# A change to a kernel

A Trainium2 kernel in Tile for eight cores. Each change is traced through the code before it is run; then its result is given, and at the end why.

## The inputs

From the reference program:

~~~python
D_MODEL = 1024
BATCH = 1
SEQ = 512
DEPTH = 1
DEC_BATCH = 1
DEC_SEQ = 256
PAST_LEN = 128
D_MIX = D_MODEL
D_ATT = D_MIX // 2
D_CONV = D_MIX - D_ATT
ATT_HEAD_DIM = 64
N_ATT_HEADS = D_ATT // (2 * ATT_HEAD_DIM)
N_MAPS = 2 * N_ATT_HEADS
V_HEAD_DIM = 2 * ATT_HEAD_DIM
CONV_WIDTH = 3
D_IN = 3 * D_ATT + 3 * D_CONV
Q_BLOCK = 128
NUM_BUCKETS = 32
MAX_DISTANCE = 128
N_GROUPS = 4
EXPERTS_PER_GROUP = 4
N_EXPERTS = N_GROUPS * EXPERTS_PER_GROUP
TOP_K_IN_GROUP = 2
D_EXPERT = 256
PLE_DIM = 256
EPS = 1e-6
kernel_name = "hymba_diffattn_shortconv_hmoe_encoder"
_drawn_inputs = setup_float32
def setup_float32(seed: int = 0) -> dict:
    key = jax.random.key(0)
    ks = jax.random.split(key, 26)
    f32 = jnp.float32
    nrm = lambda k, shape, s: jax.random.normal(k, shape, f32) * s
    gain = lambda k, shape: 1.0 + 0.02 * jax.random.normal(k, shape, f32)
    return {
        "x_prompt": nrm(ks[0], (BATCH, SEQ, D_MODEL), 1.0),
        "x_sample": nrm(ks[1], (DEC_BATCH, DEC_SEQ, D_MODEL), 1.0),
        "p_prompt": nrm(ks[2], (DEPTH, BATCH, SEQ, PLE_DIM), 1.0),
        "p_sample": nrm(ks[3], (DEPTH, DEC_BATCH, DEC_SEQ, PLE_DIM), 1.0),
        "norm_mix": gain(ks[4], (DEPTH, D_MODEL)),
        "w_in": nrm(ks[5], (DEPTH, D_MODEL, D_IN), D_MODEL ** -0.5),
        "q_norm": gain(ks[6], (DEPTH, ATT_HEAD_DIM)),
        "k_norm": gain(ks[7], (DEPTH, ATT_HEAD_DIM)),
        "lambda_q1": nrm(ks[8], (DEPTH, ATT_HEAD_DIM), 0.1),
        "lambda_k1": nrm(ks[9], (DEPTH, ATT_HEAD_DIM), 0.1),
        "lambda_q2": nrm(ks[10], (DEPTH, ATT_HEAD_DIM), 0.1),
        "lambda_k2": nrm(ks[11], (DEPTH, ATT_HEAD_DIM), 0.1),
        "attn_sub_norm": gain(ks[12], (DEPTH, V_HEAD_DIM)),
        "conv_w": nrm(ks[13], (DEPTH, CONV_WIDTH, D_CONV), CONV_WIDTH ** -0.5),
        "w_out": nrm(ks[14], (DEPTH, D_MIX, D_MODEL), D_MIX ** -0.5),
        "rel_bias": nrm(ks[15], (NUM_BUCKETS, N_MAPS), 0.1),
        "norm_ffn": gain(ks[16], (DEPTH, D_MODEL)),
        "w_group": nrm(ks[17], (DEPTH, D_MODEL, N_GROUPS), D_MODEL ** -0.5),
        "b_group": nrm(ks[18], (DEPTH, N_GROUPS), 0.01),
        "w_erouter": nrm(ks[19], (DEPTH, D_MODEL, N_EXPERTS), D_MODEL ** -0.5),
        "b_erouter": nrm(ks[20], (DEPTH, N_EXPERTS), 0.01),
        "w_gate_up": nrm(ks[21], (DEPTH, N_EXPERTS, D_MODEL, 2 * D_EXPERT), D_MODEL ** -0.5),
        "w_down": nrm(ks[22], (DEPTH, N_EXPERTS, D_EXPERT, D_MODEL), D_EXPERT ** -0.5),
        "w_ple_proj": nrm(ks[23], (DEPTH, PLE_DIM, D_MODEL), PLE_DIM ** -0.5),
        "w_ple_gate": nrm(ks[24], (DEPTH, D_MODEL, D_MODEL), D_MODEL ** -0.5),
        "ple_norm": gain(ks[25], (DEPTH, D_MODEL)),
    }
def setup_float32(seed=0):
    import zlib
    import numpy as np
    out = dict(_drawn_inputs(seed))
    spreads = {}
    factors = {'q_norm': 3.594,
     'k_norm': 2.901,
     'lambda_k1': 8.0,
     'lambda_q2': 8.0,
     'attn_sub_norm': 4.706,
     'norm_ffn': 2.847,
     'b_group': 6.245,
     'b_erouter': 5.25,
     'ple_norm': 7.369}
    for name, (base, spread) in spreads.items():
        noise = np.random.default_rng([zlib.crc32(name.encode()), seed]).standard_normal(out[name].shape)
        drawn = base * np.exp(spread * noise) if base else spread * noise
        out[name] = __import__('jax').numpy.asarray(drawn.astype(out[name].dtype))
    for name, factor in factors.items():
        out[name] = (out[name] * factor).astype(out[name].dtype)
    return out
def setup_inputs():
    return {k: jnp.asarray(v).astype(jnp.bfloat16) for k, v in setup_float32(0).items()}
~~~

## The kernel

This version passes the check below. Parts that the changes do not touch are left out, as marked.

~~~python
import numpy as np
import ml_dtypes
from concourse import mybir, bass
from concourse.libnrt import get_dma_mask_from_physical, logical_to_physical_core_id, PhysicalAddress
from concourse.kernels.custom_comms.operand import DstId, remote_transfer
F32 = mybir.dt.float32
BF = mybir.dt.bfloat16
FR = mybir.dt.float32r
I32 = mybir.dt.int32
ALU = mybir.AluOpType
ACT = mybir.ActivationFunctionType
AX = mybir.AxisListType
GROUP = [list(range(8))]
# ... lines 14 to 35 left out
def _consts():
    ident = np.eye(128)
    anti = np.eye(128)[::-1]
    blk = np.kron(np.eye(2), np.ones((64, 64))) / 64.0
    full = np.ones((128, 128)) / 128.0
    tri = np.triu(np.ones((128, 128)), 1)
    ones = np.ones((128, 128))
    iota1 = np.tile(np.arange(1, 129)[None, :], (128, 1))
    return np.concatenate([ident, anti, blk, full, tri, ones, iota1], axis=1).astype(ml_dtypes.bfloat16)
def p2p(tc, cc, sem, plan, post=None):
    for arm in tc.SwitchCoreId([mybir.EngineType.Pool], n=128):
        me = arm.logical % 8
        base = arm.logical - me
        ps = arm.pa.phys
        jobs = []
        for dr, dst, src, ne in plan(me):
            pd = logical_to_physical_core_id(base + dr, arm.node_id_4, trn_type="TRN2")
            jobs.append((get_dma_mask_from_physical(ps, pd), pd, dst, src, ne))
        jobs.sort(key=lambda j: bin(j[0]).count("1"))
        narrow = 0xFFFF
        for j in jobs:
            narrow &= j[0]
        taken, tr = 0, []
        for mask, pd, dst, src, ne in jobs:
            es = [e for e in range(16) if (mask & ~taken) >> e & 1]
            if mask == 0xFFFF and narrow != 0xFFFF:
                es.sort(key=lambda e: narrow >> e & 1)
            assert len(es) >= ne
            m = sum(1 << e for e in es[:ne])
            taken |= m
            pa = PhysicalAddress.from_phys(pd)
            tr.append(remote_transfer(dst_ids=[DstId(rid=pa.rid, pnc=pa.pnc)], dma_engine_mask=m,
                                      remote_sem=sem.sem, src=src, dst=dst))
# ... lines 69 to 74 stand in the diff
    onehot_d = nc.inline_tensor(_bucket_onehot(), name="k_onehot")
    msk = np.zeros((2, 128, 2), np.float32)
    msk[0, :, 1] = 1.0
    msk[1, :, 0] = 1.0
    msk_d = nc.inline_tensor(msk, name="k_halo")
    td = nc.dram_tensor("bias_line", [2, 1280], BF)
    pid = nc.sync.partition_id()
    s = pid % 2
    p = pid // 2
    with (
        tc.sbuf_pool(name="wts", bufs=1) as W,
        tc.sbuf_pool(name="sb", bufs=1) as B,
        tc.sbuf_pool(name="tmp", bufs=2) as TP,
        tc.psum_pool(name="ps", bufs=1) as PS,
    ):
        epst = W.tile([128, 1], F32, name="epst")
        nc.vector.memset(epst[:], EPS)
        warm = W.tile([128, 2], F32, name="warm")
        nc.vector.memset(warm[:], 1.0)
        def table(func):
            nc.scalar.activation(out=warm[:, 1:2], in_=warm[:, 0:1], func=func)
        def rsq(out, v, eps=True):
            if eps:
                nc.scalar.activation(out=out, in_=v, func=ACT.Sqrt, bias=epst[:v.shape[0], :], scale=1.0)
            else:
                nc.scalar.activation(out=out, in_=v, func=ACT.Sqrt)
            nc.vector.reciprocal(out, out)
        def acc(name="acc"):
            return PS.tile([128, 512], F32, tag="acc", bufs=4, name=name)
        def tpt(name="tpt"):
            return PS.tile([128, 1024], BF, tag="tpt", bufs=2, name=name)
        def small(name="small"):
            return PS.tile([128, 512], F32, tag="small", bufs=1, name=name)
# ... lines 108 to 117 stand in the diff
        xh = B.tile([2, 1024], BF, name="xh")
        cst = W.tile([128, 7 * 128], BF, name="cst")
        gmix = W.tile([128, 8], BF, name="gmix")
        win = W.tile([128, 6, 8, 128], BF, name="win")
        Q, K, V, BG, CG, XC = range(6)
        wv = ins["w_in"][0].rearrange("(k q) n -> q k n", q=128)
        halo = W.tile([128, 2], F32, name="halo")
        wg = W.tile([128, 8, 1024], BF, name="wg")
        oh = wg[0:32].rearrange("q k n -> q (k n)")[:, 0:1280]
        tline = wg[0:2].rearrange("q k n -> q (k n)")[:, 4096:5376]
        table(ACT.Sqrt)
        nc.scalar.dma_start(out=cst[:, 0:128], in_=consts_d[:, 0:128])
        for j in range(2):
            nc.sync.dma_start(out=xt[:, j, :], in_=xp[0, bass.ds(s * 256 + 128 * j, 128), :])
        with nc.allow_non_contiguous_dma(reason="small parameter vectors"):
            nc.scalar.dma_start(out=gmix[:], in_=ins["norm_mix"][0].rearrange("(k q) -> q k", q=128))
        nc.sync.dma_start(out=xt[:, 2, :], in_=xs[0, bass.ds(s * 128, 128), :])
        nc.sync.dma_start(out=win[:, K], in_=wv[:, :, bass.ds(p * 128 + K * 512, 128)])
        nc.sync.dma_start(out=oh[:, 0:512], in_=onehot_d[:, 256:768])
        nc.sync.dma_start(out=oh[:, 512:1024], in_=onehot_d[:, bass.ds(512 - s * 512, 512)])
        nc.sync.dma_start(out=oh[:, 1024:1280], in_=onehot_d[:, bass.ds(512 - s * 256, 256)])
        for blk_ in (Q, V, CG, XC, BG):
            nc.sync.dma_start(out=win[:, blk_], in_=wv[:, :, bass.ds(p * 128 + blk_ * 512, 128)])
# ... lines 141 to 152 left out
        with nc.allow_non_contiguous_dma(reason="small parameter vectors"):
# ... lines 154 to 159 left out
            for i, nm in enumerate(("lambda_q1", "lambda_k1", "lambda_q2", "lambda_k2")):
                gd.dma_start(out=lams[:, i, :], in_=ins[nm][0:1, :].to_broadcast([128, 64]))
        ident = cst[:, 0:128]
# ... lines 163 to 165 left out
        tri = cst[:, 512:640]
        ones = cst[:, 640:768]
        iota1 = cst[:, 768:896]
        wout = W.tile([128, 8, 1024], BF, name="wout")
# ... lines 170 to 184 left out
        for k in (4, 6, 0, 2):
            nc.sync.dma_start(out=wout[:, k:k + 2], in_=wo_v[:, k:k + 2])
        def load_mid():
            gd.tensor_copy(xres[0:1, 0:1], kvr[0:1, 0, 0:1])
# ... lines 189 to 198 left out
        def load_late():
            gd.tensor_copy(wg[0:1, 0, 0:1], call[0:1, 0, 0:1])
            wg_v = ins["w_ple_gate"][0].rearrange("(k q) n -> q k n", q=128)
            for k in range(0, 8, 2):
                nc.sync.dma_start(out=wg[:, k:k + 2], in_=wg_v[:, k:k + 2])
        def load_small():
            for w_ in (gple, wr[:, 0], gfb, brb):
                gd.tensor_copy(w_[0:1, 0:1], kvr[0:1, 0, 0:1])
            gd.memset(wr[:, :, 4:8], 0.0)
            gd.memset(brep[:], -3.0e38)
            with nc.allow_non_contiguous_dma(reason="router"):
                gd.dma_start(out=gfb[:], in_=ins["norm_ffn"][0].rearrange("(k q) -> q k", q=128))
                gd.dma_start(out=wr[:, :, 0:4], in_=ins["w_group"][0].rearrange("(k q) n -> q k n", q=128))
                gd.dma_start(out=wr[:, :, 8:24], in_=ins["w_erouter"][0].rearrange("(k q) n -> q k n", q=128))
            gd.dma_start(out=brb[:, 0:4], in_=ins["b_group"][0:1, :].to_broadcast([96, 4]))
            gd.dma_start(out=brb[:, 4:20], in_=ins["b_erouter"][0:1, :].to_broadcast([96, 16]))
            gd.dma_start(out=gple[:], in_=ins["ple_norm"][0:1, :].to_broadcast([96, 1024]))
        def router_weights():
            gd.tensor_copy(gT[:], gfb[:])
            gd.tensor_copy(brep[:, 0:4], brb[:, 0:4])
            gd.tensor_copy(brep[:, 8:24], brb[:, 4:20])
# ... lines 220 to 226 stand in the diff
            nc.vector.memset(zt[:, 0:512], 0.0)
            hhl = B.tile([128, 2, 8, 386], BF, name="hhl")
            ms = B.tile([128, 4], F32, name="ms")
            rr = B.tile([128, 4], F32, name="rr")
            id32 = W.tile([128, 128], F32, name="id32")
            nc.gpsimd.tensor_copy(id32[:], ident)
            bcol = W.tile([128, 4], F32, name="bcol")
            gcols = B.tile([128, 3], F32, name="gcols")
            cw32 = B.tile([128, 3], F32, name="cw32")
            nc.vector.memset(bcol[:], 0.0)
            nc.vector.memset(bcol[0:64, 0:1], 1.0 / 64.0)
            nc.vector.memset(bcol[64:128, 1:2], 1.0 / 64.0)
            nc.vector.memset(bcol[:, 2:3], 1.0 / 128.0)
            nc.vector.memset(ms[:, 3:4], 1.0)
            nc.vector.tensor_copy(gm32[:], gmix[:])
            gd.tensor_scalar(out=gcols[:, 0:1], in0=qg[:], scalar1=0.125, scalar2=None, op0=ALU.mult)
            gd.tensor_copy(gcols[:, 1:2], kg[:])
            gd.tensor_scalar(out=gcols[:, 2:3], in0=sg[:], scalar1=SUBSCALE, scalar2=None, op0=ALU.mult)
            gd.tensor_copy(cw32[:], cw[:])
            def square(j):
                junk = TP.tile([128, 1024], BF, name="junk", bufs=1)
# ... lines 248 to 253 left out
            def proj(o_, blk_, n, k0, k1):
                for k in range(k0, k1):
                    for l in range(2):
                        nc.tensor.matmul(o_[:, 0:n], lhsT=win[:, blk_, k, :], rhs=hhl[:, l, k, 0:n],
                                         start=k == 0 and l == 0, stop=k == 7 and l == 1)
            def xpose(k):
                t = tpt() if k % 2 else PS.tile([128, 1024], BF, tag="acc", bufs=4, name="tpa")
                for j in range(3):
                    nc.tensor.transpose(t[:, 128 * j:128 * j + 128], xt[:, j, 128 * k:128 * k + 128], ident)
                nc.scalar.activation(out=hhl[:, 0, k, 0:384], in_=t[:, 0:384], func=ACT.Copy, scale=gm32[:, k:k + 1])
                nc.vector.scalar_tensor_tensor(out=hhl[:, 1, k, 0:384], in0=t[:, 0:384], scalar=gm32[:, k:k + 1],
                                               in1=hhl[:, 0, k, 0:384], op0=ALU.mult, op1=ALU.subtract)
            def xpose_halo():
                t = tpt()
                for k in range(8):
                    nc.tensor.transpose(t[:, 2 * k:2 * k + 2], xh[:, 128 * k:128 * k + 128], ident[:2, :2])
                hf = TP.tile([128, 8, 2], F32, name="hf", bufs=1)
                nc.vector.tensor_tensor(out=hf[:], in0=t[:, 0:16].rearrange("q (k n) -> q k n", k=8),
                                        in1=gm32[:].unsqueeze(2).to_broadcast([128, 8, 2]), op=ALU.mult)
                nc.vector.tensor_copy(hhl[:, 0, :, 384:386], hf[:])
                nc.vector.tensor_tensor(out=hhl[:, 1, :, 384:386], in0=hf[:], in1=hhl[:, 0, :, 384:386],
                                        op=ALU.subtract)
            def sq_of(src, n=384):
                sq = TP.tile([128, 384], F32, name="sq")
# ... lines 278 to 285 left out
            def qk_scale(m_):
                y = TP.tile([128, 6], F32, name="y6")
                nc.vector.tensor_tensor(out=y[:], in0=m_[:, 0:6], in1=e6[:].rearrange("q j m -> q (j m)"), op=ALU.add)
                rsq(y[:], y[:], False)
                return y
            def spread(y, w, nj=3):
                o_ = small("spread")
                for j in range(nj):
                    if w == 2:
                        for m in range(2):
                            i = 2 * j + m
                            nc.tensor.matmul(o_[64 * m:64 * m + 64, 128 * j:128 * j + 128],
                                             lhsT=y[:, i:i + 1].to_broadcast([128, 64]), rhs=id32[:], start=True,
                                             stop=True)
                    else:
                        nc.tensor.matmul(o_[:, 128 * j:128 * j + 128], lhsT=y[:, j:j + 1].to_broadcast([128, 128]),
                                         rhs=id32[:], start=True, stop=True)
                return o_
            def gained(src, gcol, n=384):
                g_ = TP.tile([128, 384], F32, name="gd_")
                nc.scalar.activation(out=g_[:, 0:n], in_=src, func=ACT.Copy, scale=gcol)
                return g_
            def normed(src, sp, hi, lo):
                full = TP.tile([128, 384], F32, name="full", bufs=1)
                nc.vector.tensor_tensor(out=full[:], in0=src[:], in1=sp[:, 0:384], op=ALU.mult)
                nc.scalar.activation(out=hi, in_=full[:], func=ACT.Copy)
# ... lines 312 to 328 left out
            def bias_line(i_):
# ... lines 330 to 332 left out
                if i_ == 0:
                    nc.scalar.activation(out=tline[:, c0:c1], in_=tp_[0:2, 0:c1 - c0], func=ACT.Copy)
# ... lines 335 to 343 left out
            gd.tensor_scalar(out=e6[:], in0=ms[:, 0:3].unsqueeze(2).to_broadcast([128, 3, 2]), scalar1=EPS, scalar2=EPS,
                             op0=ALU.add, op1=ALU.mult)
# ... lines 346 to 356 left out
            def vproj(j):
                for k in range(8):
                    for l in range(2):
                        nc.tensor.matmul(vp[:, 128 * j:128 * j + 128], lhsT=hhl[:, l, k, 128 * j:128 * j + 128],
                                         rhs=win[:, V, k, :], start=k == 0 and l == 0, stop=k == 7 and l == 1)
# ... lines 362 to 370 left out
            vf = TP.tile([128, 384], F32, name="vf", tag="full", bufs=1)
            nc.vector.tensor_tensor(out=vf[:].rearrange("q (j n) -> q j n", j=3),
                                    in0=vp[:, 0:384].rearrange("q (j n) -> q j n", j=3),
                                    in1=rr[:, 0:3].unsqueeze(2).to_broadcast([128, 3, 128]), op=ALU.mult)
            nc.scalar.activation(out=kvo[:, 0, 384:768], in_=vf[:], func=ACT.Copy)
# ... lines 376 to 381 left out
            p2p(tc, cc, cc.sems[0], lambda r: [(r ^ 1, kvr[:], kvo[:], 16)])
            cc.wait_inc(cc.sems[0], 16, acquire=[kvr[:]])
# ... lines 384 to 394 left out
            nc.tensor.matmul(rbp[:, 384:386], lhsT=rr[:2, 3:4].to_broadcast([2, 128]), rhs=id32[:2, :2], start=True,
                             stop=True)
            wm_ = PS.tile([128, 512], F32, tag="otp", bufs=1, name="wm0")
            for _ in range(4):
                nc.tensor.matmul(wm_[:], lhsT=ident, rhs=cst[:, 0:512], start=True, stop=True)
            rb_ = B.tile([128, 386], F32, name="rb_")
            nc.scalar.activation(out=rb_[:], in_=rbp[:, 0:386], func=ACT.Copy)
# ... lines 402 to 407 left out
            nc.vector.tensor_reduce(out=lam[:, 0:2], in_=lj[:], axis=AX.X, op=ALU.add)
            nc.scalar.activation(out=lam[:, 0:2], in_=lam[:, 0:2], func=ACT.Exp)
            nc.vector.tensor_tensor(out=lam[:, 3:4], in0=lam[:, 1:2], in1=lam[:, 0:1], op=ALU.subtract)
            nc.vector.tensor_scalar(out=lam[:, 2:3], in0=lam[:, 3:4], scalar1=-(0.8 - 0.6), scalar2=None, op0=ALU.add)
            otp = PS.tile([128, 512], F32, tag="otp", bufs=1, name="otp")
            def scores1(j, m):
# ... lines 414 to 423 left out
                for c, kk in ((0, kvo), (half, kvr)):
# ... lines 425 to 428 left out
            def soft(j, scs):
                n = 512 if j < 2 else 256
                pr = []
                sums = TP.tile([128, 4], F32, name="sums")
                for m in range(2):
                    nmx = TP.tile([128, 1], F32, name="nmx", bufs=4)
                    nc.vector.tensor_reduce(out=nmx[:], in_=scs[m][:, 0:n], axis=AX.X, op=ALU.max, negate=True)
                    pt_ = TP.tile([128, 512], F32, name=f"pt{m}", bufs=3 - m)
                    nc.scalar.activation(out=pt_[:, 0:n], in_=scs[m][:, 0:n], func=ACT.Exp, bias=nmx[:], scale=1.0,
                                         accum_out=sums[:, m:m + 1])
                    pr.append(pt_)
                return pr, sums
            def mixed(j, pr, sums):
# ... lines 442 to 445 left out
                dg = TP.tile([128, 128], F32, name="dg", bufs=3)
                nc.scalar.activation(out=dg[:], in_=id32[:], func=ACT.Copy, scale=sums[:, 2:3])
                nc.vector.scalar_tensor_tensor(out=pr[0][:, 0:n], in0=pr[1][:, 0:n], scalar=sums[:, 3:4],
                                               in1=pr[0][:, 0:n], op0=ALU.mult, op1=ALU.add)
# ... lines 450 to 457 left out
            def trans_hi(j, at):
                n = 512 if j < 2 else 256
                ats = TP.tile([128, 2, 512], BF, name="ats", bufs=3)
                nc.scalar.activation(out=ats[:, 0, 0:n], in_=at[:, 0:n], func=ACT.Copy)
# ... lines 462 to 465 left out
            def pv(j, ats):
                nk = 4 if j < 2 else 2
                for k in range(nk):
                    src = kvo if k < nk // 2 else kvr
# ... lines 470 to 479 left out
            s0.append(scores1(0, 1))
# ... lines 481 to 504 left out
            for t_ in (1, 2):
                gd.tensor_scalar(out=cb[:], in0=yp[:, t_:t_ + 386], scalar1=cw32[:, t_:t_ + 1], scalar2=None, op0=ALU.mult)
                gd.tensor_tensor(out=ca[:], in0=ca[:], in1=cb[:], op=ALU.add)
# ... lines 508 to 522 left out
            nc.scalar.activation(out=osc[:, :, 0, :], in_=cnf[:], func=ACT.Copy)
# ... lines 524 to 526 left out
            p2p(tc, cc, cc.sems[6], lambda r: [(2 * q + r % 2, orc[:, r // 2, :], oc_v[:, q, :], 4) for q in range(4)])
            cc.wait_inc(cc.sems[6], 16, acquire=[orc[:]])
# ... lines 529 to 533 left out
            oy = TP.tile([128, 3], F32, name="oy")
# ... lines 535 to 537 left out
            def outproj(hh, a, src, first, last, qs=range(4)):
                cs = slice(512 * hh, 512 * hh + 512)
                if first:
                    nc.tensor.matmul(xps[hh][:96, :], lhsT=ident[:96, :96], rhs=xres[:, cs], start=True, stop=False)
                for q in qs:
                    for l in range(2):
                        nc.tensor.matmul(xps[hh][:96, :], lhsT=src[:, q, 96 * l:96 * l + 96],
                                         rhs=wout[:, 4 * a + q, cs], start=False, stop=last and q == 3 and l == 1)
            outproj(0, 1, orc, True, False, (0,))
# ... lines 547 to 551 left out
            nc.scalar.activation(out=osa[:, :, 0, :], in_=onf[:], func=ACT.Copy)
            nc.vector.tensor_tensor(out=osa[:, :, 1, :], in0=onf[:], in1=osa[:, :, 0, :], op=ALU.subtract)
            ov = osa[:].rearrange("q w a t -> q w (a t)")
            p2p(tc, cc, cc.sems[1], lambda r: [(2 * q + r % 2, ora[:, r // 2, :], ov[:, q, :], 4) for q in range(4)])
            cc.wait_inc(cc.sems[1], 16, acquire=[ora[:]])
            router_weights()
            outproj(0, 1, orc, False, False, (1, 2, 3))
            pT = B.tile([128, 2, 96], BF, name="pT")
            t = tpt()
            for k in range(2):
                nc.tensor.transpose(t[:, 96 * k:96 * k + 96], pe_in[:, 128 * k:128 * k + 128], ident[:96, :96])
            nc.vector.tensor_copy(pT[:], t[:, 0:192].rearrange("q (k n) -> q k n", k=2))
            outproj(1, 1, orc, True, False)
            x1f = xt[:96].rearrange("q j n -> q (j n)")[:, 0:2048].bitcast(F32)
            x1h = B.tile([96, 1024], BF, name="x1h")
            x1l = B.tile([96, 1024], BF, name="x1l")
            fin = B.tile([96, 2, 512], BF, name="fin")
            comb = B.tile([96, 8, 4], BF, name="comb")
            nc.vector.memset(comb[:, :, 3:4], 0.0)
            st = B.tile([96, 8], F32, name="st")
            x1T = B.tile([128, 2, 2, 4, 96], BF, name="x1T")
            rt = B.tile([96, 32], F32, name="rt")
            t1 = B.tile([96, 8], F32, name="t1")
            t2 = B.tile([96, 8], F32, name="t2")
            for t_ in (t1, t2):
                nc.vector.memset(t_[:], 1.0e38)
            def filler(n, name):
                wm_ = small(name)
                for _ in range(n):
# ... lines 581 to 589 stand in the diff
                                     accum_out=st[:, hh:hh + 1])
            def half_T(hh, l, src, t):
                for k in range(4):
                    c = 512 * hh + 128 * k
                    nc.tensor.transpose(t[:, 384 * l + 96 * k:384 * l + 96 * k + 96], src[:, c:c + 128],
                                        ident[:96, :96])
            def evac_hi(hh, t):
                nc.scalar.activation(out=x1T[:, hh, 0], in_=t[:, 0:384].rearrange("q (k n) -> q k n", k=4), func=ACT.Copy)
            def evac_lo(hh, t):
                nc.vector.tensor_copy(x1T[:, hh, 1], t[:, 384:768].rearrange("q (k n) -> q k n", k=4))
            lp = PS.tile([128, 512], F32, tag="otp", bufs=1, name="lp")
            def logits(hh, a_):
                for b_ in range(2 - a_):
                    for k in range(4):
                        nc.tensor.matmul(lp[:96, 0:24], lhsT=x1T[:, hh, a_, k, :], rhs=gwr[:, b_, 4 * hh + k, :],
                                         start=hh == 0 and a_ + b_ + k == 0, stop=hh == 1 and a_ == 1 and k == 3)
            outproj(0, 0, ora, False, True)
            nc.scalar.activation(out=x1h[:, 0:512], in_=xps[0][:96, :], func=ACT.Copy)
            spare(0)
            nc.vector.tensor_tensor(out=x1l[:, 0:512], in0=xps[0][:96, :], in1=x1h[:, 0:512], op=ALU.subtract)
            square_x1(0)
            nc.vector.tensor_scalar(out=st[:, 4:5], in0=st[:, 0:1], scalar1=EPS, scalar2=None, op0=ALU.add)
            outproj(1, 0, ora, False, True, (0, 1))
            th0 = tpt()
            half_T(0, 0, x1h, th0)
            evac_hi(0, th0)
            outproj(1, 0, ora, False, True, (2, 3))
            tl0 = tpt()
            half_T(0, 1, x1l, tl0)
            nc.scalar.activation(out=x1h[:, 512:1024], in_=xps[1][:96, :], func=ACT.Copy)
            spare(1)
            evac_lo(0, tl0)
            nc.vector.tensor_tensor(out=x1l[:, 512:1024], in0=xps[1][:96, :], in1=x1h[:, 512:1024], op=ALU.subtract)
            logits(0, 0)
            th1 = tpt()
            half_T(1, 0, x1h, th1)
# ... lines 626 to 639 left out
            for hh in range(2):
# ... lines 641 to 644 left out
                ep.append(e_)
            filler(12, "wm1")
            nc.vector.tensor_copy(comb[:, :, 2:3], st[:, 3:4].unsqueeze(1).to_broadcast([96, 8, 1]))
            lg = B.tile([96, 24], F32, name="lg")
            nc.vector.scalar_tensor_tensor(out=lg[:], in0=lp[:96, 0:24], scalar=st[:, 3:4], in1=brep[:], op0=ALU.mult,
                                           op1=ALU.add)
# ... lines 651 to 658 left out
                                 accum_out=rt[:, 9:10])
            el = B.tile([96, 16], F32, name="el")
            nc.vector.tensor_tensor(out=el[:].rearrange("q (g j) -> q g j", g=4),
                                    in0=lg[:, 8:24].rearrange("q (g j) -> q g j", g=4),
                                    in1=rt[:, 0:4].unsqueeze(2).to_broadcast([96, 4, 4]), op=ALU.add)
            m8 = rt[:, 16:24]
            nc.vector.max(out=m8, in_=el[:])
            nc.vector.tensor_copy(t2[:, 0:2], m8[:, 0:2])
            nc.vector.tensor_scalar(out=rt[:, 10:11], in0=m8[:, 0:1], scalar1=-1.0, scalar2=None, op0=ALU.mult)
            e16 = B.tile([96, 16], F32, name="e16")
            sel = B.tile([96, 16], F32, name="sel")
            nc.scalar.activation(out=e16[:], in_=el[:], func=ACT.Exp, bias=rt[:, 10:11], scale=1.0)
            for hh in range(2):
                junk = TP.tile([128, 1024], BF, name="junk", bufs=1)
                nc.scalar.activation(out=junk[:96, 0:512], in_=ep[hh][:96, :], func=ACT.Square, scale=1.0 / 32.0,
                                     accum_out=es_[:, hh:hh + 1])
                nc.scalar.activation(out=eh[:, 512 * hh:512 * hh + 512], in_=ep[hh][:96, :], func=ACT.Copy)
            nc.vector.match_replace(out=sel[:], in_to_replace=t2[:], in_values=el[:], imm_value=3.0e38)
            nc.vector.reciprocal(rt[:, 11:12], rt[:, 9:10])
            nc.vector.scalar_tensor_tensor(out=e16[:], in0=sel[:], scalar=2.0e38, in1=e16[:], op0=ALU.is_ge,
                                           op1=ALU.mult, accum_out=rt[:, 12:13])
# ... lines 680 to 744 stand in the diff
                    nc.vector.reciprocal(es_[:, 3:4], es_[:, 3:4])
                    gd.tensor_scalar(out=eh[:], in0=eh[:], scalar1=es_[:, 3:4], scalar2=0.5, op0=ALU.mult, op1=ALU.mult)
                    gd.tensor_tensor(out=eh[:], in0=eh[:], in1=gple[:], op=ALU.mult)
                    gd.tensor_tensor(out=x1f, in0=x1h[:], in1=x1l[:], op=ALU.add)
                for k in range(8):
                    src = gp[k // 2][:, 256 * (k % 2):256 * (k % 2) + 256]
                    if k // 2 % 2:
                        nc.vector.tensor_scalar(out=xg[:, k, :], in0=src, scalar1=gT[:, k:k + 1], scalar2=None,
                                                op0=ALU.mult)
                    else:
                        nc.scalar.activation(out=xg[:, k, :], in_=src, func=ACT.Copy, scale=gT[:, k:k + 1])
                acs = []
                for e in range(2):
                    gu = acc("gu")
                    for f in range(4):
                        for k in (0, 2, 1, 3, 4, 6, 5, 7):
                            nc.tensor.matmul(gu[:, 128 * f:128 * f + 128], lhsT=wgu[:, e, k, 128 * f:128 * f + 128],
                                             rhs=xg[:, k, CAP * e:CAP * e + CAP], start=k == 0, stop=k == 7)
                    th = TP.tile([128, 256], F32, name="th", tag="ats", bufs=3)
                    nc.scalar.activation(out=th[:], in_=gu[:, 0:256], func=ACT.Tanh, scale=0.5)
                    nc.vector.scalar_tensor_tensor(out=th[:], in0=th[:], scalar=1.0, in1=gu[:, 0:256], op0=ALU.add,
                                                   op1=ALU.mult)
                    ac = TP.tile([128, 256], BF, name="ac")
                    nc.vector.scalar_tensor_tensor(out=ac[:], in0=th[:], scalar=0.5, in1=gu[:, 256:512], op0=ALU.mult,
                                                   op1=ALU.mult)
                    acs.append(ac)
                    if e == 0 and rnd == 0:
                        count()
# ... lines 773 to 783 stand in the diff
                        for f in range(2):
                            nc.tensor.matmul(y_[:], lhsT=acs[e][:, 128 * f:128 * f + 128],
                                             rhs=wd[:, e, f, 512 * hh:512 * hh + 512], start=f == 0, stop=f == 1)
                        if e:
                            nc.vector.tensor_copy(ysb[:, e, 512 * hh:512 * hh + 512], y_[:])
# ... lines 789 to 811 stand in the diff
                tt = [PS.tile([128, 512], F32, tag=t_, bufs=1, name="sumT") for t_ in ("otp", "small")]
                zz = [acc("z0"), acc("z1")]
                x2 = win[:96, 0:2].rearrange("q b k n -> q (b k n)").bitcast(F32)
                for hh in range(2):
                    for k in range(4):
                        for i_, src in enumerate((x1h, x1l)):
                            nc.tensor.matmul(tt[hh][:, 96 * k:96 * k + 96],
                                             lhsT=src[:, 512 * hh + 128 * k:512 * hh + 128 * k + 128],
                                             rhs=ident[:96, :96], start=k + i_ == 0, stop=False)
                def total(hh):
                    cs = slice(512 * hh, 512 * hh + 512)
                    for k in range(4):
                        for r in range(8):
                            nc.tensor.matmul(tt[hh][:, 96 * k:96 * k + 96], lhsT=prcv[:, hh, r, 128 * k:128 * k + 128],
                                             rhs=ident[:96, :96], start=False, stop=k == 3 and r == 7)
                    for k in (0, 2):
                        nc.scalar.activation(out=x2T[:, hh, k:k + 2],
                                             in_=tt[hh][:, 96 * k:96 * k + 192].rearrange("q (k n) -> q k n", k=2),
                                             func=ACT.Copy)
                    for r in range(3):
                        gd.tensor_tensor(out=x1f[:, cs], in0=x1f[:, cs], in1=prcv[:, hh, r], op=ALU.add)
# ... lines 833 to 853 stand in the diff
                    nc.vector.tensor_tensor(out=fin[:, hh], in0=th2[:], in1=x2[:, cs], op=ALU.add)
                    sem = cc.sems[5 if hh == 0 else 9]
                    p2p(tc, cc, sem, lambda r: [(0, fall[:, hh, r], fin[:, hh], 16 if r < 4 else 8)],
                        post=lambda r: cc.wait_inc(sem, 96, acquire=[fall[:, hh]]) if r == 0 else None)
                for hh in range(2):
                    fv = fall[:, hh].rearrange("t (w u) d -> t w u d", u=2)
                    for u in range(2):
                        nc.sync.dma_start(out=o0[:, :, u, 512 * hh:512 * hh + 512], in_=fv[0:64, :, u, :])
                        nc.scalar.dma_start(out=o1[:, :, u, 512 * hh:512 * hh + 512], in_=fv[64:96, :, u, :])
            moe_round(0)
            nmax = nc.values_load(cnti[0:1, 0:1], min_val=0, max_val=768)
            with tc.If(nmax <= CAP, preferred_fallthrough_block=True) as fits:
                for hh in range(2):
                    scatter(0, hh)
                    send(hh)
                finish()
            with fits.Else():
                for hh in range(2):
                    scatter(0, hh)
                for rnd in range(1, 6):
                    moe_round(rnd)
# ... lines 875 to 879 left out
~~~

## The check

Each version is built for the chip and then run in the instruction-level simulator with its race detector on. The run must end, and the outputs must be finite and agree with the reference within bounds. A version can fail by a data race, a semaphore race, a deadlock, NaN or inf, wrong values, a read of memory that it has not written, or a refusal by the build. The simulator fills memory that was never written with NaN and refuses most reads of bytes that still belong to an earlier tile. Tile gives a tile its slot at its first write; tiles of one tag take their slots in the order in which the code first writes them, while other ready work may be reordered; a deadlock over slots is found when the kernel is built. The race detector takes semaphore waits and drains, with what follows from them, as order. Queue order serves between TensorE's matmuls and transposes, except in the row-tile case below; on another engine it does not order a compute instruction's write after an earlier compute instruction's read, whatever the distance. It also counts as data races, when nothing orders them, two engines on one PSUM bank and 32-partition quadrant, reads included; two matmuls from different row tiles of one tiling mode into one bank and quadrant; and two Pool instructions in which different Q7 cores both read or both write the same 16 partitions, the cores being counted from each operand's start partition. A wait on an engine's compute instruction covers its earlier compute instructions. Most reads of SBUF or PSUM bytes last written under another tensor's name are refused, padding included.

## Change 1, to the kernel above

~~~diff
--- before.py
+++ after.py
@@ -69,6 +69,14 @@
         cc.remote_dma_fused(tr)
         if post:
             post(me)
+def pieces(r):
+    out, row = [], 0
+    while row < 96:
+        t, q = divmod(96 * r + row, 128)
+        n = min(96 - row, 128 - q)
+        out.append((row, n, t, q))
+        row += n
+    return out
 def kernel(tc, ins, outs):
     nc = tc.nc
     consts_d = nc.inline_tensor(_consts(), name="k_consts")
@@ -108,10 +116,11 @@
         kvr = B.tile([128, 2, 768], BF, name="kvr")
         ora = B.tile([128, 4, 192], BF, name="ora")
         orc = B.tile([128, 4, 192], BF, name="orc")
-        hall = B.tile([96, 2, 8, 512], BF, name="hall")
-        call = B.tile([96, 8, 4], BF, name="call")
+        hb = B.tile([128, 8192], BF, name="hall")
+        hall = hb[:, 0:6144].rearrange("q (h r n) -> q h r n", h=2, r=6)
+        call = B.tile([128, 6, 4], BF, name="call")
         prcv = B.tile([96, 2, 8, 512], BF, name="prcv")
-        fall = hall
+        fall = hb[:96].rearrange("q (h r n) -> q h r n", h=2, r=8)
         xp, xs = ins["x_prompt"], ins["x_sample"]
         gd = nc.gpsimd
         xt = B.tile([128, 3, 1024], BF, name="xt")
@@ -220,7 +229,7 @@
             gd.tensor_tensor(out=wrf[:], in0=wr[:], in1=gT[:].unsqueeze(2).to_broadcast([128, 8, 24]), op=ALU.mult)
             gd.tensor_copy(gwr[:, 0], wrf[:])
             gd.tensor_tensor(out=gwr[:, 1], in0=wrf[:], in1=gwr[:, 0], op=ALU.subtract)
-        with tc.collective(replica_groups=GROUP, shared_outs=[kvr[:], ora[:], orc[:], hall[:], call[:], prcv[:]],
+        with tc.collective(replica_groups=GROUP, shared_outs=[kvr[:], ora[:], orc[:], hb[:], call[:], prcv[:]],
                            sems=10) as cc, tc.manual_schedule(engines={mybir.EngineType.PE, mybir.EngineType.Activation, mybir.EngineType.DVE, mybir.EngineType.SP}):
             gm32 = B.tile([128, 8], F32, name="gm32")
             zt = TP.tile([128, 768], BF, name="zt", tag="full", bufs=1)
@@ -581,9 +590,12 @@
                     nc.tensor.matmul(wm_[:], lhsT=ident, rhs=cst[:, 0:512], start=True, stop=True)
             def spare(hh):
                 sem = cc.sems[2 if hh == 0 else 8]
-                inc = cc.remote_dma_broadcast_einops(hall[:, hh], x1h[:, 512 * hh:512 * hh + 512], remote_sem=sem,
-                                                     repeat="R p f -> S p R f")
-                cc.wait_inc(sem, inc, acquire=[hall[:, hh]])
+                def plan(r):
+                    ps_ = pieces(r)
+                    return [(d, hall[q:q + n, hh, t], x1h[row:row + n, 512 * hh:512 * hh + 512], 2 // len(ps_))
+                            for d in range(8) for row, n, t, q in ps_]
+                p2p(tc, cc, sem, plan)
+                cc.wait_inc(sem, 16, acquire=[hall[:, hh]])
             def square_x1(hh):
                 junk = TP.tile([128, 1024], BF, name="junk", bufs=1)
                 nc.scalar.activation(out=junk[:96, 0:512], in_=xps[hh][:96, :], func=ACT.Square, scale=1.0 / 32.0,
@@ -680,65 +692,67 @@
             nc.vector.reciprocal(rt[:, 13:14], rt[:, 12:13])
             nc.vector.tensor_scalar(out=comb[:, :, 0:2], in0=e16[:].rearrange("q (w e) -> q w e", w=8), scalar1=rt[:, 13:14], scalar2=rt[:, 11:12], op0=ALU.mult,
                                     op1=ALU.mult)
-            inc = cc.remote_dma_broadcast_einops(call[:], comb[:].rearrange("q w e -> q (w e)"), remote_sem=cc.sems[3],
-                                                 rearrange="R p (S e) -> S p R e")
-            cc.wait_inc(cc.sems[3], inc, acquire=[call[:]])
+            def plan_c(r):
+                ps_ = pieces(r)
+                return [(d, call[q:q + n, t], comb[row:row + n, d], 2 // len(ps_)) for d in range(8)
+                        for row, n, t, q in ps_]
+            p2p(tc, cc, cc.sems[3], plan_c)
+            cc.wait_inc(cc.sems[3], 16, acquire=[call[:]])
             load_late()
             nc.vector.tensor_tensor(out=es_[:, 2:3], in0=es_[:, 0:1], in1=es_[:, 1:2], op=ALU.add)
             nc.scalar.activation(out=es_[:, 3:4], in_=es_[:, 2:3], func=ACT.Sqrt, bias=epst[:96, :], scale=1.0)
             table(ACT.Tanh)
-            mk = B.tile([96, 8, 2], BF, name="mk")
+            mk = B.tile([128, 6, 2], BF, name="mk")
             nc.vector.tensor_scalar(out=mk[:], in0=call[:, :, 0:2], scalar1=0.0, scalar2=None, op0=ALU.is_gt)
-            c32 = B.tile([96, 8, 4], F32, name="c32")
+            c32 = B.tile([128, 6, 4], F32, name="c32")
             nc.vector.tensor_copy(c32[:], call[:])
             pp = PS.tile([128, 512], F32, tag="otp", bufs=1, name="pp")
-            ppv = pp[:96, 0:16].rearrange("q (r e) -> q r e", r=8)
-            nc.tensor.matmul(pp[:96, 0:16], lhsT=tri[:96, :96], rhs=mk[:].rearrange("q r e -> q (r e)"), start=True,
-                             stop=False)
-            for r in range(7):
-                nc.tensor.matmul(ppv[:, r + 1:8, :], lhsT=ones[:96, :96],
-                                 rhs=mk[:, r:r + 1, :].to_broadcast([96, 7 - r, 2]), start=False, stop=r == 6)
-            pos1 = B.tile([96, 16], F32, name="pos1")
-            nc.vector.scalar_tensor_tensor(out=pos1[:], in0=pp[:96, 0:16], scalar=1.0,
+            ppv = pp[:, 0:12].rearrange("q (r e) -> q r e", r=6)
+            nc.tensor.matmul(pp[:, 0:12], lhsT=tri, rhs=mk[:].rearrange("q r e -> q (r e)"), start=True, stop=False)
+            for r in range(5):
+                nc.tensor.matmul(ppv[:, r + 1:6, :], lhsT=ones, rhs=mk[:, r:r + 1, :].to_broadcast([128, 5 - r, 2]),
+                                 start=False, stop=r == 4)
+            pos1 = B.tile([128, 12], F32, name="pos1")
+            nc.vector.scalar_tensor_tensor(out=pos1[:], in0=pp[:, 0:12], scalar=1.0,
                                            in1=mk[:].rearrange("q r e -> q (r e)"), op0=ALU.add, op1=ALU.mult)
             cnt = B.tile([1, 2], F32, name="cnt")
             cnti = B.tile([1, 1], I32, name="cnti")
             def count():
                 cntp = small("cntp")
-                for r in range(8):
-                    nc.tensor.matmul(cntp[0:1, 0:2], lhsT=ones[:96, 0:1], rhs=mk[:, r, :], start=r == 0, stop=r == 7)
+                for r in range(6):
+                    nc.tensor.matmul(cntp[0:1, 0:2], lhsT=ones[:, 0:1], rhs=mk[:, r, :], start=r == 0, stop=r == 5)
                 nc.vector.tensor_reduce(out=cnt[:, 0:1], in_=cntp[0:1, 0:2], axis=AX.X, op=ALU.max)
                 nc.vector.tensor_copy(cnti[:], cnt[:, 0:1])
-            psend = wout[:96].rearrange("q k n -> q (k n)").rearrange("q (h r n) -> q h r n", h=2, r=8)
-            pg = win[:96, 0:2].rearrange("q b k n -> q (b k n)").rearrange("q (r e c) -> q r e c", r=8, e=2)
-            pw = win[:96, 2:4].rearrange("q b k n -> q (b k n)").rearrange("q (r e c) -> q r e c", r=8, e=2)
+            psend = wout[:].rearrange("q k n -> q (k n)")[:, 0:6144].rearrange("q (h r n) -> q h r n", h=2, r=6)
+            pg = win[:, 0:2].rearrange("q b k n -> q (b k n)")[:, 0:1536].rearrange("q (r e c) -> q r e c", r=6, e=2)
+            pw = win[:, 2:4].rearrange("q b k n -> q (b k n)")[:, 0:1536].rearrange("q (r e c) -> q r e c", r=6, e=2)
             xg = hhl[:, 0].rearrange("q k n -> q (k n)")[:, 0:2048].rearrange("q (k n) -> q k n", k=8)
-            ptw = hhl[:, 1].rearrange("q k n -> q (k n)")[:, 0:1536].rearrange("q (e r n) -> q e r n", e=2, r=8)
+            ptw = hhl[:, 1].rearrange("q k n -> q (k n)")[:, 0:1536].rearrange("q (e r n) -> q e r n", e=2, r=6)
             ysb = win[:, 4:6].rearrange("q b k n -> q b (k n)")
             def moe_round(rnd):
                 if rnd == 0:
                     pos = pos1
                 else:
-                    pos = TP.tile([96, 16], F32, name="posr")
+                    pos = TP.tile([128, 12], F32, name="posr")
                     nc.vector.tensor_scalar(out=pos[:], in0=pos1[:], scalar1=-float(CAP * rnd), scalar2=None,
                                             op0=ALU.add)
-                for r in range(8):
+                for r in range(6):
                     for e in range(2):
-                        nc.vector.tensor_scalar(out=pg[:, r, e, :], in0=iota1[:96, :],
+                        nc.vector.tensor_scalar(out=pg[:, r, e, :], in0=iota1,
                                                 scalar1=pos[:, 2 * r + e:2 * r + e + 1],
                                                 scalar2=c32[:, r, 2:3], op0=ALU.is_equal, op1=ALU.mult)
                 if rnd == 0:
                     filler(4, "wm3")
                 gp = [acc("xgp") for _ in range(4)]
-                for r in range(8):
+                for r in range(6):
                     for k in range(8):
                         nc.tensor.matmul(gp[k // 2][:, 256 * (k % 2):256 * (k % 2) + 256],
                                          lhsT=hall[:, k // 4, r, 128 * (k % 4):128 * (k % 4) + 128],
                                          rhs=pg[:, r].rearrange("q e c -> q (e c)"), start=r == 0 and k % 2 == 0,
-                                         stop=r == 7 and k % 2 == 1)
-                for r in range(8):
+                                         stop=r == 5 and k % 2 == 1)
+                for r in range(6):
                     for e in range(2):
-                        nc.vector.tensor_scalar(out=pw[:, r, e, :], in0=iota1[:96, :],
+                        nc.vector.tensor_scalar(out=pw[:, r, e, :], in0=iota1,
                                                 scalar1=pos[:, 2 * r + e:2 * r + e + 1],
                                                 scalar2=c32[:, r, e:e + 1], op0=ALU.is_equal, op1=ALU.mult)
                 if rnd == 0:
@@ -773,11 +787,11 @@
                 tw = []
                 for e in range(2):
                     t_ = tpt()
-                    for r in range(8):
-                        nc.tensor.transpose(t_[:, 96 * r:96 * r + 96], pw[:, r, e, :], ident[:96, :96])
+                    for r in range(6):
+                        nc.tensor.transpose(t_[:, 128 * r:128 * r + 128], pw[:, r, e, :], ident)
                     tw.append(t_)
-                nc.scalar.activation(out=ptw[:, 0], in_=tw[0][:, 0:768].rearrange("q (r n) -> q r n", r=8), func=ACT.Copy)
-                nc.vector.tensor_copy(ptw[:, 1], tw[1][:, 0:768].rearrange("q (r n) -> q r n", r=8))
+                nc.scalar.activation(out=ptw[:, 0], in_=tw[0][:, 0:768].rearrange("q (r n) -> q r n", r=6), func=ACT.Copy)
+                nc.vector.tensor_copy(ptw[:, 1], tw[1][:, 0:768].rearrange("q (r n) -> q r n", r=6))
                 for hh in range(2):
                     for e in range(2):
                         y_ = acc("yp_")
@@ -789,23 +803,25 @@
                         else:
                             nc.scalar.activation(out=ysb[:, e, 512 * hh:512 * hh + 512], in_=y_[:], func=ACT.Copy)
             def scatter(rnd, hh):
-                for r in range(8):
+                for r in range(6):
                     o_ = acc("so")
                     for e in range(2):
-                        nc.tensor.matmul(o_[:96, :], lhsT=ptw[:, e, r, :], rhs=ysb[:, e, 512 * hh:512 * hh + 512],
+                        nc.tensor.matmul(o_[:], lhsT=ptw[:, e, r, :], rhs=ysb[:, e, 512 * hh:512 * hh + 512],
                                          start=e == 0, stop=e == 1)
                     if rnd:
-                        nc.vector.tensor_tensor(out=psend[:, hh, r], in0=o_[:96, :], in1=psend[:, hh, r], op=ALU.add)
+                        nc.vector.tensor_tensor(out=psend[:, hh, r], in0=o_[:], in1=psend[:, hh, r], op=ALU.add)
                     elif r % 2:
-                        nc.vector.tensor_copy(psend[:, hh, r], o_[:96, :])
+                        nc.vector.tensor_copy(psend[:, hh, r], o_[:])
                     else:
-                        nc.scalar.activation(out=psend[:, hh, r], in_=o_[:96, :], func=ACT.Copy)
+                        nc.scalar.activation(out=psend[:, hh, r], in_=o_[:], func=ACT.Copy)
             x2T = x1T[:].rearrange("q a b k n -> q (a b) k n")
             def send(hh):
                 sem = cc.sems[4 if hh == 0 else 7]
-                inc = cc.remote_dma_broadcast_einops(prcv[:, hh], psend[:, hh], remote_sem=sem,
-                                                     rearrange="R p S f -> S p R f")
-                cc.wait_inc(sem, inc, acquire=[prcv[:, hh]])
+                def plan(r):
+                    return [(d, prcv[row:row + n, hh, r], psend[q:q + n, hh, t], 2 // len(pieces(d)))
+                            for d in range(8) for row, n, t, q in pieces(d)]
+                p2p(tc, cc, sem, plan)
+                cc.wait_inc(sem, 16, acquire=[prcv[:, hh]])
             o0 = outs[0][0].rearrange("(u w t) d -> t w u d", u=2, w=4)
             o1 = outs[1][0].rearrange("(u w t) d -> t w u d", u=2, w=4)
             def finish():
@@ -833,21 +849,25 @@
                     nc.vector.tensor_tensor(out=x2[:, cs], in0=prcv[:, hh, 3], in1=prcv[:, hh, 4], op=ALU.add)
                     for r in range(5, 8):
                         nc.vector.tensor_tensor(out=x2[:, cs], in0=x2[:, cs], in1=prcv[:, hh, r], op=ALU.add)
-                    nc.vector.tensor_tensor(out=x2[:, cs], in0=x2[:, cs], in1=x1f[:, cs], op=ALU.add)
-                def gate(h_, hh):
-                    for k in range(4):
+                    if hh == 0:
+                        nc.vector.tensor_tensor(out=x2[:, cs], in0=x2[:, cs], in1=x1f[:, cs], op=ALU.add)
+                def gate(h_, hh, ks=range(4)):
+                    for k in ks:
                         nc.tensor.matmul(zz[h_][:96, :], lhsT=x2T[:, hh, k, :],
                                          rhs=wg[:, 4 * hh + k, 512 * h_:512 * h_ + 512], start=hh == 0 and k == 0,
                                          stop=hh == 1 and k == 3)
                 total(0)
                 gate(0, 0)
                 total(1)
-                gate(1, 0)
+                gate(1, 0, (0, 1))
                 gate(0, 1)
+                gate(1, 0, (2, 3))
                 gate(1, 1)
                 for hh in range(2):
                     cs = slice(512 * hh, 512 * hh + 512)
                     th2 = TP.tile([96, 512], F32, name="th2", tag="pt1")
+                    if hh:
+                        nc.vector.tensor_tensor(out=x2[:, cs], in0=x2[:, cs], in1=x1f[:, cs], op=ALU.add)
                     nc.scalar.activation(out=th2[:], in_=zz[hh][:96, :], func=ACT.Tanh, scale=0.5)
                     nc.vector.scalar_tensor_tensor(out=th2[:], in0=th2[:], scalar=1.0, in1=eh[:, cs], op0=ALU.add,
                                                    op1=ALU.mult)
~~~

### Trace

1. The diff in order.
 - `pieces(r)`: maps a core's 96 rows to (row, n, t, q) in 128-row tiles.
 - `hb` [128, 8192] BF named "hall"; `hall` is its first 6144 columns as (h=2, r=6, n=512); `fall` is `hb[:96]` as (2, 8, 512). `call` becomes [128, 6, 4]. `shared_outs` takes `hb[:]`.
 - `spare`: broadcast replaced by `p2p` on sems 2 and 8, wait of 16.
 - `comb` exchange: `p2p` on sem 3, wait of 16.
 - `mk`, `c32`, `pp`, `pos1`, `count`, `psend`, `pg`, `pw`, `ptw`, `posr`, gather and transposes: 8 blocks of 96 become 6 of 128. PSUM tags otp, small, acc, tpt.
 - `scatter`: 6 outputs of 128 partitions. `send`: `p2p` on sems 4 and 7, wait of 16.
 - `finish`: the `x1f` add of the second half moves later; `gate` is split by `ks`.

2. `pieces` by hand. r=0: (0, 96, 0, 0). r=1 starts at global row 96: (0, 32, 0, 96), then (32, 64, 1, 0). r=2 starts at 192: (0, 64, 1, 64), then (64, 32, 2, 0). r=3 starts at 288: (0, 96, 2, 32). r=4 at 384 repeats r=0 with t=3. r=7 starts at 672: (0, 96, 5, 32), ending at 768. The eight cores cover 6·128 = 768 rows once each, with no hole and no overlap. Piece counts are 1,2,2,1,1,2,2,1.

3. Do the semaphore counts meet the waits? The scale comes from `p2p(... [(r ^ 1, kvr[:], kvo[:], 16)])` with a wait of 16, and from the 4·16 + 4·8 = 96 of `fall`: a transfer raises the remote semaphore by its engine count. In `spare`, a sender with one piece gives each d one transfer of `2 // 1` = 2 engines; with two pieces, two transfers of 1. Each receiver gets 2 from each of 8 senders, 16. `plan_c` is the same. In `send`, core r gives d `len(pieces(d))` transfers totalling 2, and d receives 8·2 = 16. Partial completion cannot reach 16. Each of sems 2, 8, 3, 4, 7 has one use on an executed path in the printed lines, the two `send` branches being exclusive as far as line 875 on is concerned; those lines are left out.

4. Does `assert len(es) >= ne` hold? Each sender asks for 16 engines in all: 8·2 or 16·1, and in `send` 4·2 + 8·1. The plan to core 0 shows that cores 0 to 3 get 16 engines toward it and cores 4 to 7 at least 8. If four destinations have an 8-engine mask, they need 8 together and sort first. Destinations with the full mask sort `es.sort(key=lambda e: narrow >> e & 1)`, taking the other 8. If the narrow masks differ, the other three narrow destinations have taken at most 6 of 16, so an 8-wide mask still has 2. The values of the masks are the library's, but this demand matches the 4·4 of the sems[6] plan, which mixes four destinations of both halves. No failing arm follows.

5. Are the transfers legal? `x1h[row:row+n, 0:512]` to `hall[q:q+n, hh, t]`: [n, 512] on both sides. `comb[row:row+n, d]` to `call[q:q+n, t]`: [n, 4]. `psend[q:q+n, hh, t]` to `prcv[row:row+n, hh, r]`: [n, 512]. Partitions are stepped by dim 0 alone, and q + n never exceeds 128. The start partitions differ between source and destination, which is ordinary for a DMA. Engine shares divide: 96 over 2, 64 or 32 over 1.

6. Is every byte written before it is read? `hall[:, hh]` has 128·6 rows, filled by step 2, before `wait_inc` with `acquire=[hall[:, hh]]`. `call` likewise, so `mk` and `c32` see no gap on partitions 96 to 127. `load_late` reads `call[0:1, 0, 0:1]`, from core 0. All six columns groups of `psend` are written for rnd 0 by `scatter(0, hh)` before `send`. Columns 6144 to 8191 of `hb` are read only through `fall`, whose eight r-blocks are all written.

7. The overlay moved: `fall[:, 0]` is columns 0 to 4095, but `hall[:, 1]` begins at 3072. May a remote `fin` of half 0 land on `hall[:, 1]` that core 0 still reads? A remote `fin[:, 0]` follows that core's `total(0)`, which follows its wait on sem 4, which needs core 0's `psend`. Core 0's `psend` follows `ysb`, `acs`, `xg`, and `xg` is made from all four `gp` tiles, k=0..7, so both halves of `hall` have been read. In the multi-round branch, every round's gather is traced before the left-out tail, and the sends there are not visible. The writes of sem 8 into `hall[:, 1]` have also landed, as the gather waits for them. Columns 4096 to 6143 under `fall[:, 1]` follow the same chain. No unordered pair.

8. Prefix sums. `tri` strict upper gives rows q' < q of the same t. For r=0, `ones` with `mk[:, 0:1, :]` broadcast to [128, 5, 2] into `ppv[:, 1:6]`; r=2 into `ppv[:, 3:6]` with count 3; r=4 into `ppv[:, 5:6]`, `stop=r == 4`. The first matmul writes all 12 columns with start, the rest add, all K=128 and so one row tile. Global token order is 96r+row as before, so `pos1` keeps its values. `count` sums r=0..5 with lhsT [128, 1]. Maximum 768 still fits `max_val`.

9. Shapes of the overlays. `pg` and `pw`: 1536 = 6·2·128 of 2048 columns. `psend`: 6144 of 8192. `ptw`: 1536 = 2·6·128. Scalar index `2 * r + e` tops at 11 of 12. Gather: lhsT [128, 128], rhs [128, 256], `start` at r=0 with even k clears the bank, odd k at r=0 overwrites clear bits, `stop` at r=5. The PSUM skill page allows this: one clear, disjoint columns. Transposes: r=5 writes columns 640 to 767 of a 1024-column BF bank, input 128×128 with full `ident`, output dtype equal to input. Evacuation views 768 as (6, 128), matching `ptw[:, e]`.

10. `scatter`: `o_[:]` [128, 512] F32 fills one bank; six acc tiles cycle through 4 slots, each evacuated by ACT or DVE in turn. GpSimd touches none of these. After six tiles, slot order changes but each waits on the earlier evacuation; no reader lies later in PE order than the writer it frees.

11. Source reuse: `x1h`, `comb`, `psend` are read by DMAs in flight. The sent columns of `x1h` and `comb` have no later writer in the printed lines; `psend` is updated in rounds 1 to 5 in the Else arm, while the printed `send` stands in the other arm. `x2` overlays `pg` in `win`, whose reads precede `prcv` by the chain of step 7.

12. `finish`. PE order: total(0), gate(0,0), total(1), zz[1] k=0,1, gate(0,1), zz[1] k=2,3, gate(1,1). For zz[1] `start` is met at hh=0, k=0 only and `stop` last; all 8 k are issued for each bank. zz[0] and zz[1] are separate acc tiles. The moved `x2 += x1f` for half 1 stands in the hh=1 pass, before `in1=x2[:, cs]`. Could DVE waiting there on Pool deadlock? Pool's half-1 `x1f` adds need only `prcv[:, 1]`; should Pool instead do the half-0 `fin` exchange first, that needs only this core's `fin[:, 0]`, which DVE has already finished. No cycle.

13. Space: `hb` is 16 KiB per partition, as the old `hall`; the other tiles shrink or keep their padded size.

14. Weighing: the riskiest new accesses are the `fall[:, 0]` writes across the half boundary of `hall`, closed by `xg` depending on all of `gp` before any `psend`, and the sixteen-engine share-out, closed by each sender's demand of 16 in all. Counts, coverage and shapes agree. What stays unseen is the builder's handling of sixteen transfers in one fused call. A pass is forecast.

Verdict before the run: it passes the check (chance of passing: 82 in 100).

### Result

The version read memory that it had not written, or went out of bounds.

~~~text
concourse.bass_interp.WorkerFailure: Worker process crashed during simulation: 2 (exit code 1), 3 (exit code 1), 4 (exit code 1), 5 (exit code 1), 6 (exit code 1), 7 (exit code 1), 8 (exit code 1)
Worker 2 raised RuntimeError: Attempt to read data for sbuf tensor hall_115 (id: 11) accessed memory that's partially uninitialized
(The other workers' errors are in this exception's `raised`, and on stderr.)
~~~

## Trying a fix

The message names `hall_115`, the tile `hb`, as partially unwritten, and its worker list is 2 to 8: seven of eight processes. The line that fits is the output load at the end of `finish`, `in_=fv[0:64, :, u, :]` and `in_=fv[64:96, :, u, :]`, which every core executes. Only core 0 receives `fin`. The other seven read what `hall` left there. Before the change that was 2·8·512 = 8192 columns, all filled on all cores. Now `hall` fills 2·6·512 = 6144, while `fall[:, 1]` reads columns 4096 to 8191, so 6144 to 8191 are unwritten on cores 1 to 7. The line `hall = hb[:, 0:6144]...` set it off; step 6 holds only for core 0. A repair must write `hb[:96, 6144:8192]` on every core, before peers can send. Doing so ahead of the collective keeps the layout and transfers. `call` and `prcv` are filled everywhere.

~~~diff
--- before.py
+++ after.py
@@ -122,4 +122,5 @@
         prcv = B.tile([96, 2, 8, 512], BF, name="prcv")
         fall = hb[:96].rearrange("q (h r n) -> q h r n", h=2, r=8)
+        nc.vector.memset(hb[:96, 6144:8192], 0.0)
         xp, xs = ins["x_prompt"], ins["x_sample"]
         gd = nc.gpsimd
~~~

The memset fills exactly the columns of `fall` that `hall` leaves out, so the output loads of cores 1 to 7 find written bytes. On core 0 a remote `fin[:, 1]` needs core 0's second `psend`, whose DVE copies come after the memset, so no race should arise. The space total is unchanged. What remains is how the collective takes a shared buffer written before its entry, and a race among the new transfers that the crash may have hidden. Chance of passing: 77 in 100.

The patched version passed the check.

The run confirms that writing these columns ahead of the collective cures the fault for the check; it was not run on a chip. "A repair must write `hb[:96, 6144:8192]` on every core" is too strong: on core 0 the peers' `fin` writes them. Keeping the output DMAs to core 0 is another place to mend. The patch only quiets the check: cores 1 to 7 still store bytes that are no result, and core 0's result is what it was. Nothing of change 1 is given up; the price is one DVE memset. The order that the `psend` copies give it on core 0 was not tested alone, and in the multi-round branch the sends stand in lines that are left out.

## Why change 1 failed

The rule is the check's: it refuses most reads, a DMA's read of its source included, of memory that nothing has written on that core, be it the core itself or a peer's transfer. A send with one destination, as in `lambda r: [(0, fall[:, hh, r], fin[:, hh], 16 if r < 4 else 8)]`, writes nothing on the senders other than that destination. What protected the output DMAs before was `fall = hall`: one extent, filled on each core by the broadcast. The seven cores stored old `hall` data then too, so only core 0's result can count.

On a chip. Only the checker objects to this; by the code and the pages no harm to the result on a chip follows (not run).

The trace in hindsight. Step 6 went wrong: "Columns 6144 to 8191 of `hb` are read only through `fall`, whose eight r-blocks are all written." It took the eight senders as eight written blocks without asking which core receives them.

The printed plan has destination `0` as its first field, the wait carries `if r == 0`, and the output DMAs stand in `finish` under no test of the core. Following a core with r=1 would have shown it. Step 7 looked at the same moved boundary, but only for overwrites on core 0, and step 14 ranked that among the two riskiest accesses. Step 14's "Counts, coverage and shapes agree" is false in its coverage, for the same reason as step 6.

Step 13 noted that `hb` keeps 16 KiB, yet did not note that the exchange now fills only 12 KiB of it per partition. The pieces of step 2, the totals of 16 in step 3 and the overlay shapes of step 9 stand, and the patched version keeps those lines unchanged.

To carry over. When a buffer's exchange is made smaller than an alias that shares its bytes, trace each read of the alias on every core, including cores that are not the destination of the later send, and find the writer of each byte there.
